# A change to a kernel

A Trainium2 kernel in raw Bass. Each change is traced through the code before it is run; then its result is given, and at the end why.

## The inputs

From the reference program:

~~~python
D_MODEL = 1024
BATCH = 1
SEQ = 1024
DEPTH = 1
DEC_BATCH = 8
DEC_SEQ = 4
PAST_LEN = 512
PAGE_SIZE = 128
HEAD_DIM = 64
MIX_W = D_MODEL
RW_W = MIX_W // 2
ATT_W = MIX_W - RW_W
RW_HEADS = RW_W // HEAD_DIM
ATT_HEADS = ATT_W // HEAD_DIM
IDX_HEADS = 4
IDX_DIM = 64
MAX_TOPK = 256
Q_BLOCK = 128
W_LORA = 64
A_LORA = 64
G_LORA = 128
GN_EPS = 64e-5
LN_EPS = 1e-5
D_FF = 11 * D_MODEL // 4
CONV_W = 3
NUM_BUCKETS = 32
MAX_DISTANCE = 128
DEEPNORM_ALPHA = (2 * DEPTH) ** 0.25
DEEPNORM_BETA = (8 * DEPTH) ** -0.25
SHIFT_COLS = 3 * RW_W + W_LORA + A_LORA + G_LORA
ATT_COLS = 3 * ATT_W + IDX_HEADS * IDX_DIM + IDX_DIM + IDX_HEADS
IN_COLS = SHIFT_COLS + ATT_COLS
kernel_name = 'rwkv7_dsa_hybrid_step'
~~~

The reference program's inputs, by name, type and shape:

~~~text
x_prompt: float32 [1, 1024, 1024]
x_sample: float32 [8, 4, 1024]
cache_k: float32 [1, 40, 128, 8, 64]
cache_v: float32 [1, 40, 128, 8, 64]
cache_kidx: float32 [1, 40, 128, 64]
page_table: int32 [8, 4]
state_wkv: float32 [1, 8, 8, 64, 64]
state_shift: float32 [1, 8, 1, 1792]
state_conv: float32 [1, 8, 2, 2816]
rel_bias: float32 [32, 8]
w_in: float32 [1, 1024, 3652]
shift_mu: float32 [1, 1792]
rw_w0: float32 [1, 512]
rw_w_up: float32 [1, 64, 512]
rw_a0: float32 [1, 512]
rw_a_up: float32 [1, 64, 512]
rw_g_up: float32 [1, 128, 512]
rw_k_k: float32 [1, 512]
rw_k_a: float32 [1, 512]
rw_r_k: float32 [1, 8, 64]
rw_gn_g: float32 [1, 512]
rw_gn_b: float32 [1, 512]
w_out: float32 [1, 1024, 1024]
ln1_g: float32 [1, 1024]
ln1_b: float32 [1, 1024]
ffn_w_up: float32 [1, 1024, 5632]
ffn_conv_w: float32 [1, 3, 2816]
ffn_conv_b: float32 [1, 2816]
ffn_w_down: float32 [1, 2816, 1024]
ln2_g: float32 [1, 1024]
ln2_b: float32 [1, 1024]
~~~

## The kernel

This version passes the check below. Parts that the changes do not touch are left out, as marked.

~~~python
import math
from contextlib import ExitStack
import numpy as np
import concourse.bass as bass
from concourse import mybir
F32 = mybir.dt.float32
F16 = mybir.dt.float16
I32 = mybir.dt.int32
U32 = mybir.dt.uint32
ALU = mybir.AluOpType
ACT = mybir.ActivationFunctionType
AX = mybir.AxisListType
P = 128
DM = 1024
# ... lines 15 to 18 left out
KT = DM // P
D = 64
H = 8
HP = H // 2
# ... lines 23 to 51 left out
G0 = CO0 + 1700
# ... lines 53 to 78 left out
FIRST_ITEM = {12: (("derive", 0),), 22: (("place", 0), ("lmix", 0)), 23: (("lmix", 1), ("lshift", 0)),
              24: (("lshift", 1), ("ltanh", 0), ("scale", 0, 0)), 25: (("ltanh", 1), ("scale", 0, 1), ("shift", 0, 0)),
              26: (("square", 0), ("scale", 0, 2), ("shift", 0, 1)), 27: (("ss", 0), ("ln", 0), ("shift", 0, 2)),
              28: (("norm", 0), ("gate", 0)), 29: (("scan", 0), ("exp", 0, 0), ("exp", 0, 1)), 30: (("km", 0), ("fin", 0, 0)),
              31: (("fin", 0, 1), ("fin", 0, 2))}
# ... lines 84 to 134 left out
            b.add(("index", j, k0, h), "act")
            if (n, h) == WI_STEP:
                b.add(("wi", 0), "act")
        if n in BIAS_STEPS:
            b.add(BIAS_STEPS[n], "act")
    for k in range(2):
        b.add(("sindex", k), "act")
    b.add(("row", SL_V, 0), "act")
    token_rows(SL_V, "act", 1, 0, lambda: [b.add(("sisum", k), "dve") for k in range(2)])
    token_rows(SL_V + 1, "act")
    for s in range(SL_Q, SL_RW + 6):
        cols(s)
    cols(SL_RW + 6, (0,))
    for kind, u in att_order():
        if kind == "col":
            b.add(("col", SL_RW + 6, 1, u), "act")
            b.last_of_slab[SL_RW + 6] = len(b.by) - 1
            continue
        if kind == "rw":
            rw_step_banks(b, *u)
            continue
        if kind[0] == "s":
            sample_banks(b, kind, u)
            continue
        j, hp = UNITS[u]
        if kind == "lg":
            for q in range(1 if j < 4 else 2):
                for h in (2 * hp, 2 * hp + 1):
                    b.add(("lg", j, h, q), "dve")
        if kind == "pt":
            for h in (2 * hp, 2 * hp + 1):
                for q in range(len(blocks4(j))):
                    b.add(("pt", j, h, q), pt_by(j, h, q))
        if kind == "av":
            b.add(("av", j, hp), "dve")
    rw_banks(b)
    late_banks(b, cols, token_rows)
    return b
def sample_banks(b, kind, g):
    if kind == "slogits":
        for k in (1, 0):
            b.add(("slg", g, k), "dve")
    if kind == "sprobs":
        for k in range(2):
            b.add(("spt", g, k), "act")
    if kind == "svalues":
        b.add(("sav", g), "act")
    if kind == "sheads":
        b.add(("sat", g), "act")
NI = 2 * HP
# ... lines 185 to 196 stand in the diff
             (2, "tl", 3): ("zx",), (2, "sm", 1): ("zwt",), (2, "am"): ("zws",), (2, "xi"): ("zy",), (2, "bv"): ("zst",), (2, "lp", 1): ("zcen",),
             (3, "bo"): ("zout",), (2, "gh"): ("zvar",), (2, "exp", 0): ("zrstd",), (3, "lx", 3): ("zfo",), (3, "tl", 1): ("zmxl",)}
RW_DRAIN = (
    ("lp", "b", 3), ("ch", "c", 1), ("rstd", "d"), ("ch", "c", 2), ("lx", "b", 3), ("ch", "c", 3), ("lp", "b", 4), ("ch", "c", 4), ("zg", "d"),
    ("fo", "d", 0), ("fo", "d", 1), ("fo", "d", 2), ("ch", "c", 5), ("lx", "b", 4), ("ch", "c", 6), ("lp", "b", 5), ("mxl", "d"), ("y", "c"),
    ("ch", "c", 7), ("lx", "b", 5), ("cen", "c"), ("wz", "b"), ("var", "c"), ("gh", "b"), ("ry", "b"), ("ch", "b", 0), ("rstd", "c"),
    ("ch", "b", 1), ("split", "", 0), ("ch", "b", 2), ("ch", "b", 3), ("ch", "b", 4), ("ch", "b", 5), ("ch", "b", 6), ("fo", "c", 0), ("fo", "c", 1),
    ("y", "b"), ("split", "", 1), ("zg", "c"), ("fo", "c", 2), ("cen", "b"), ("mxl", "c"), ("ch", "b", 7), ("out", "b", 0), ("var", "b"),
    ("out", "b", 1), ("rstd", "b"), ("zg", "b"), ("out", "b", 2), ("out", "b", 3), ("out", "b", 4), ("fo", "b", 0), ("fo", "b", 1),
    ("fo", "b", 2), ("mxl", "b"))
def rw_order():
    steps = []
    for k in range(1, NI + 1):
        items = {"p": k, "a": k - 1, "b": k - 2, "c": k - 3, "d": k - 4}
        for kind, who, *x in RW_PERIOD:
            if who == "z0":
                if k == 1:
                    steps.append((kind, 0))
                continue
            first = k == 1 and who == "a" and kind in ("fin", "norm", "exp", "km")
            if not 0 <= items[who] < NI or first:
                continue
            steps.append((kind, items[who], *x))
            steps += [(name, 0) for name in RW_SAMPLE.get((k, kind, *x), ())]
    first = [n for n, step in enumerate(RW_PERIOD) if step == RW_DRAIN[0]][0]
    items = {"a": NI, "b": NI - 1, "c": NI - 2, "d": NI - 3}
    for kind, who, *x in RW_PERIOD[:first]:
        if who in ("b", "c", "d"):
            steps.append((kind, items[who], *x))
    for kind, who, *x in RW_DRAIN:
        steps.append((kind, *x) if kind == "split" else (kind, items[who], *x))
    return steps
RW_BANKS = {
    "gate": (("zw", "act"), ("za", "act")), "ss": (("ss", "dve"),), "bo": (("bo", "dve"),), "bv": (("bv", "act"),),
    "am": (("am", 0, "act"), ("am", 1, "act")), "wz": (("wz", 0, "act"), ("wz", 1, "act")),
    "gh": (("gr", 0, "dve"), ("gr", 1, "dve"), ("h", 0, "dve"), ("h", 1, "dve")),
    "ry": (("y0", 0, "act"), ("y0", 1, "act")),
    "y": (("y", "dve"),), "cen": (("cen", "act"),), "var": (("var", "act"),), "zg": (("zg", "dve"),),
    "zgate": (("zzw", "dve"), ("zza", "dve"), ("zzg", "act")), "zsquare": (("zss", "dve"),), "zbo": (("zbo", "dve"),),
    "ztl": (("ztl", "act"),), "zsm": (("zsm", "dve"), ("zam", "dve")), "za2": (("za2", "act"), ("zbv", "act")),
    "zx": (("zx", "dve"),), "zwt": (("zwt", 0, "act"), ("zwt", 1, "act"), ("zz", "act")),
    "zws": (("zws", 0, "dve"), ("zws", 1, "dve")), "zy": (("zys", "act"), ("zyu", 0, "dve"), ("zyu", 1, "dve")),
    "zload": tuple(("zload", c, "act") for c in range(HP)), "zout": tuple(("zout", c, "act") for c in range(HP)),
    "zst": tuple(("zst", c, "dve") for c in range(HP)), "zcen": (("zcen", "act"),), "zvar": (("zvar", "act"),)}
def rw_step_banks(b, kind, i, *x):
    for name, *y, by in RW_BANKS.get(kind, ()):
        b.add((name, i, *y), by)
    if kind == "ch":
        b.add(("ch", i, *x), "dve")
    if kind == "tl":
        b.add(("tl", i, *x), "act")
    if kind == "sm":
        for h in range(2):
            b.add(("sm", i, *x, h), "dve")
    if kind == "lp":
# ... lines 252 to 254 left out
    if kind == "lx":
# ... lines 256 to 361 left out
    before, upto = j < t, j <= t
# ... lines 363 to 380 left out
def step_kernel(nc, i, o):
    ctx = ExitStack()
    with ctx:
# ... lines 384 to 387 left out
        def words(at, *shape):
            n = int(np.prod(shape))
            a = arena[:, at:at + n]
            if len(shape) == 2:
                return a.rearrange("p (a b) -> p a b", b=shape[1])
            if len(shape) == 3:
                return a.rearrange("p (a b c) -> p a b c", b=shape[1], c=shape[2])
            if len(shape) == 4:
                return a.rearrange("p (a b c d) -> p a b c d", b=shape[1], c=shape[2], d=shape[3])
            return a
# ... lines 398 to 405 left out
        MXH = [halves(MX0 + q * half, KT // 2, TOK) for q in range(2)]
        MXL = [halves(MX0 + q * half + half // 2, KT // 2, TOK) for q in range(2)]
# ... lines 408 to 410 left out
        UP0 = G0 + TOK * HSPILL
        HB = [G0 + TOK * h_slot(f) for f in range(FT)]
# ... lines 413 to 422 left out
        TF = [words(G0 + 4 * TH2 * q, 4, TH2) for q in range(3)]
        cursor = [CO0]
        def const(*shape):
            at = cursor[0]
            cursor[0] += int(np.prod(shape))
            assert cursor[0] <= G0
# ... lines 429 to 439 left out
        MU, W0, A0, KKP, KAP, RKP, GNG, GNB = (
# ... lines 441 to 453 left out
        QT = words(G0, HP, TOK)
        KTT = words(G0 + HP * TOK, HP, TOK)
        VT = words(G0 + 2 * HP * TOK, TQ + 1, H * D)
        IX0 = G0 + 2 * HP * TOK + (TQ + 1) * H * D
# ... lines 458 to 469 left out
        XF = words(G0, KT, TOK)
        OHT = words(G0 + KT * TOK, 3 * P)
        OHS = words(G0 + KT * TOK + 3 * P, NT, LS)
        RBI = words(G0 + KT * TOK + 3 * P + NT * LS, NT, H * NT)
        RBW = words(G0 + KT * TOK + 3 * P + NT * LS + NT * H * NT, H, P)
        BST = words(IX0, H, 3 * P)
        assert H * 3 * P <= NIX and KT * TOK + 3 * P + NT * LS + NT * H * NT + H * P <= IX0 - G0
        KIP = words(G0 + HP * TOK, NB // 2, PAST)
        QIB = words(G0 + HP * TOK + NB // 2 * PAST, NB // 2, 2 * NT * IH)
        SRL = words(G0 + HP * TOK + NB // 2 * PAST + P, LS)
# ... lines 480 to 510 left out
        freed = {"act": sem("freed_by_act"), "dve": sem("freed_by_dve")}
# ... lines 512 to 546 left out
        def emptied(eng, name):
            n = plan.number(name)
            eng.wait_ge(freed[plan.by[n]], plan.nth[n])
# ... lines 550 to 554 left out
        wkv_out, wkvs_out, rconsts_in, rawl_in, raw_in, zr_in, s_in, lowrank_in, mx_ready = (sem(n) for n in (
            "wkv_out", "wkvs_out", "rconsts_in", "rawl_in", "raw_in", "zr_in", "s_in", "lowrank_in", "mx_ready"))
# ... lines 557 to 667 left out
            if kind == "sheads" and g == 1:
                dve.wait_ge(aos_hi, 1)
                dve.scalar_tensor_tensor(MXL[1][:, :, T:TOK], AOS, XS, MXH[1][:, :, T:TOK], ALU.mult,
                                         ALU.subtract).then_inc(aos_lo, 1)
        def sample_queries(dve, link):
            dve.wait_ge(slab_lo, SL_OUT)
            link(dve.memset(QBD, 0.0))
            for hp in range(HP):
                for s2 in range(2):
                    s, h = slice(D * s2, D * s2 + D), 2 * hp + s2
                    last = dve.tensor_copy(QBD[s, :, hp, NT * h:NT * h + NT],
                                           QT[s, hp, T:TOK].rearrange("p (b t) -> p b t", t=NT))
            last.then_inc(qbd_ready, 1)
        def page_numbers(sp, r):
            at = [PG * (4 * (r % 2) + q) + g for q in range(4) for g in range(PG)]
            return [sp.value_load(PTB[0:1, n:n + 1], min_val=0, max_val=NPOOL - 1) for n in at]
        def load_pages(sp, r, q, pages):
            for g in range(PG):
                page = pages[PG * q + g]
                dst, cache = (SKB[q][:, g], i["kcache"]) if r < 2 else (SVB[q][:, g], i["vcache"])
                src = cache[bass.ds(page, 1)]
                src = src.rearrange("a p h s -> (a p) h s") if r < 2 else src.rearrange("a p n -> (a p) n")
                sp.dma_start(dst, src).then_inc(pages_in[q], 16)
        cursor = [WR0]
        def region(*shape):
            at = cursor[0]
            cursor[0] += int(np.prod(shape))
            return words(at, *shape)
        KS, RS, THA, SG = (region(HT) for _ in range(4))
        assert cursor[0] == WR0 + SW
        LOR = region(2, UC)
        KRB = region(3, HT)
        ONES2 = region(P)
        DCC = region(HP, 2 * TQ)
        assert cursor[0] <= WR0 + 3 * SW
        RAWL = words(cursor[0], 2, UC + 1)
        LL, E2, TM, TM2, KK = (region(HT) for _ in range(5))
        assert 2 * (UC + 1) <= 5 * HT
        RAW = region(3, HT + 1)
        VS, BE, GA = (region(HT) for _ in range(3))
        EX = region(8, C + 1)
        assert cursor[0] <= CO0
        KM = words(XT0 + 7680, HT)
        RESET = arena[:, XT0 + 7680 + HT:XT0 + 7680 + HT + HT // 2].bitcast(mybir.dt.bfloat16)
        assert 7680 + HT + HT // 2 <= KT * TOK
        WAUP = words(MX0 + half - 2 * TOK // 2, H * D)
        X1E = 5
        cursor[0] = G0 + X1E * DM
        YS, SQ, YC, RSTD, FO, GS, HD, RT = (region(HT) for _ in range(8))
        NORM = [(YS, SQ, YC, RSTD, FO)] * (NI - 1) + [tuple(words(XT0 + HT * n, HT) for n in range(5))]
# ... lines 718 to 724 stand in the diff
        ZTL = region(2, 3, D)
        assert cursor[0] <= END, cursor[0] - END
        SETS = (XT0, SET1)
        SM = [words(a, 8, 4, C) for a in SETS]
        TL = [words(a + 2048, 4, 3, P) for a in SETS]
        AM = [words(a + 3584, 8, C) for a in SETS]
        AL = [[words(a + 4096 + 512 * n, 8, C) for n in range(2)] for a in SETS]
        WZ = [words(a + 4096, 8, P) for a in SETS]
        TI = [words(a + 5120, 4, 2, C) for a in SETS]
        XI = [words(a + 5632, 8, C) for a in SETS]
        PP = [words(a + 6144, 2, 4, C // 2) for a in SETS]
        KB = [words(a + 6656, 8, 2, D) for a in SETS]
        GS3, HD3 = (a.rearrange("p (n i) -> p n i", i=D) for a in (GS, HD))
        RT3 = RT.rearrange("p (k t) -> p k t", t=P)
        cursor[0] = G0
        ZX = region(12, NS)
        ZE1, ZSQ, ZBE, ZGA, ZBON, ZGG, ZY, ZYC, ZRS, ZFO = (region(HP, NS) for _ in range(10))
        ZKR = region(HP, 2, NS)
        ZSM = region(2, 4, NS)
        ZAMS, ZIN, ZA2, ZXI = (region(2, NS) for _ in range(4))
        ZKB = region(2, 2, D)
        ZWT = region(2, 2, NS)
        ZZ = region(2, D)
        assert cursor[0] <= G0 + X1E * DM - 2048
        XZ = words(G0 + X1E * DM - 2048, HP, NB // 2, P)
        ZUE, ZVE = (words(G0 + X1E * DM - 2048 + 1024 * k, 2, NB * D) for k in range(2))
        SZ = words(G0 + X1E * DM, HP, NB * D)
        cursor[0] = SET1
        ZR, ZP = (region(12, NS) for _ in range(2))
        ZA = region(8, NS)
        ZLL, ZE2, ZE3, ZN, ZKK, ZKM = (region(HP, NS) for _ in range(6))
        ZRES = arena[:, cursor[0]:cursor[0] + HP * NS // 2].bitcast(mybir.dt.bfloat16)
        assert cursor[0] + HP * NS // 2 <= SET1 + 7680
        def rcon(name, *shape):
            at, n = RCONST_AT[name]
            a = RC[:, at:at + n]
            return a.rearrange("p (a b) -> p a b", b=shape[1]) if len(shape) == 2 else a
        MSM, ML, EYE2 = rcon("msm"), rcon("ml", 5, C), rcon("eye2")
        CEN, ZMSK, ZAM, EYE32, BSEL = (rcon(n) for n in ("cen", "zmsk", "zam", "eye32", "bsel"))
        BOTH = (slice(0, D), slice(D, P))
        flat = lambda a: a.rearrange("p a b -> p (a b)")
        per_entry = lambda a: a.rearrange("p (b i) -> p b i", i=D)
        kr_pair = lambda i: KRB[:, 0:2 + i % 2:1 + i % 2, :]
        def changed(a, l):
            return a.rearrange("p (n x m) -> p n x m", x=2, m=1 << l)[:, :, 1, :]
        def sampled(a):
            return a[:, T:UC].rearrange("p (b x) -> p b x", x=NT + 1)[:, :, 1:]
        def rw_raw_dma(sp, i):
            c, g = divmod(i, 2)
            for n, t in enumerate((c, 4 + c, 8 + c)):
                if g == 0:
                    sp.dma_start(RAW[:, n, 1:HT + 1], prw[t, :, 0:HT]).then_inc(raw_in, 16)
                else:
                    sp.dma_start(RAW[:, n, :], prw[t, :, HT - 1:T]).then_inc(raw_in, 16)
        def rw_first_sync(sp):
            emptied(sp, ("sat", 1))
            sp.wait_ge(aos_lo, 1)
            sp.wait_ge(outs_done, 16 * outs[0])
            sp.wait_ge(v_out, 32)
            for n in range(2):
                sp.dma_start(RAWL[:, n, 1:T + 1], prw[12 + n, :, 0:T]).then_inc(rawl_in, 16)
                sp.dma_start(RAWL[:, n, T + 1:UC + 1].rearrange("p (b x) -> p b x", x=NT + 1)[:, :, 1:],
                             prw[12 + n, :, T:TOK].rearrange("p (b t) -> p b t", t=NT)).then_inc(rawl_in, 16)
            rw_raw_dma(sp, 0)
            sp.dma_start(WAUP[0:D, :], i["w_up"]).then_inc(lowrank_in, 16)
            sp.dma_start(WAUP[D:P, :], i["a_up"]).then_inc(lowrank_in, 16)
            at, n = RCONST_AT["ones2"]
            sp.dma_start(ONES2, i["rconsts"][:, at:at + n]).then_inc(ones2_in, 16)
            sp.wait_ge(shifted, 3)
            rw_raw_dma(sp, 1)
        def rw_sync(sp, load_slab):
            sp.wait_ge(heads_lo, len(UNITS))
            n = RCONST_AT["msm"][1]
            sp.dma_start(RC[:, 0:n], i["rconsts"][:, 0:n]).then_inc(masks_in, 16)
            sp.dma_start(ZR, prw[0:12, :, T:TOK].rearrange("t p n -> p t n")).then_inc(zr_in, 16)
            sp.dma_start(GUP, i["g_up"]).then_inc(gup_in, 16)
            sp.dma_start(RC[:, n:], i["rconsts"][:, n:]).then_inc(rconsts_in, 16)
            state = lambda a, c, k, h: a[c].rearrange("(b k h o) i j -> k h (o i) b j", b=NB // 2, k=2, h=2)[k, h]
            for c in range(HP):
                for k, h in ((k, h) for k in range(2) for h in range(2)):
                    sp.dma_start(XZ[BOTH[k], c, :, D * h:D * h + D], state(i["wkv"], c, k, h)).then_inc(s_in, 16)
            def resid_tile(t):
                sp.dma_start(X1[:, t, :], i["x"][P * t:P * t + P]).then_inc(resid_in, 16)
            for n in range(2, NI):
                sp.wait_ge(shifted, 3 * n)
                rw_raw_dma(sp, n)
                if n == 3:
                    emptied(sp, ("zout", 0, HP - 1))
                    for c in range(HP):
                        for k, h in ((k, h) for k in range(2) for h in range(2)):
                            sp.dma_start(state(o["wkv_s"], c, k, h), XZ[BOTH[k], c, :, D * h:D * h + D]).then_inc(wkvs_out, 16)
                if n == 4:
                    sp.wait_ge(wkvs_out, 16 * 4 * HP)
                    sp.wait_ge(z_done, 1)
                if 4 <= n < NI:
                    sp.wait_ge(filled, plan.number(("y0", n - 3, 1)) + 1)
                    resid_tile(n - 4)
                if n >= 5 and n % 2 == 1:
                    c = (n - 5) // 2
                    emptied(sp, ("ch", 2 * c + 1, 7))
                    sp.dma_start(o["wkv_p"][c], ST[:, 2 * TQ, :]).then_inc(wkv_out, 16)
            sp.wait_ge(p_done, NI)
            emptied(sp, ("bo", NI - 1))
            sp.wait_ge(filled, plan.number(("y0", NI - 2, 1)) + 1)
            load_slab(SL_OUT)
            emptied(sp, ("x", NI - 1, 1, 1))
# ... lines 831 to 836 stand in the diff
                emptied(sp, ("ch", 2 * c + 1, 7))
                sp.dma_start(o["wkv_p"][c], ST[:, 2 * TQ, :]).then_inc(wkv_out, 16)
        def rw_tensor(pe, mm, out_halves):
            low = {"zw": (BOTH[0], 0, WAUP), "za": (BOTH[1], 0, WAUP), "zg": (slice(0, P), 1, GUP)}
            def low_rank(i, name):
                (s, q, up), c = low[name], i // 2
                b = open_bank(pe, (name, i))
                mm(b[:, :], up[s, P * c:P * c + P], LOR[s, q, HT * (i % 2):HT * (i % 2) + HT], True, True).then_inc(filled, 1)
            def gate(i):
                if i == 0:
                    pe.wait_ge(lowrank_in, 32)
                    pe.wait_ge(lor_ready, 2)
                low_rank(i, "zw")
                low_rank(i, "za")
            def channel_sums(name, i, lhs, rhs, n=HT):
                b = open_bank(pe, (name, i))
                mm(b[:, 0:n], lhs, rhs, True, True).then_inc(filled, 1)
            def ss(i):
                if i == 0:
                    pe.wait_ge(ones2_in, 16)
                pe.wait_ge(sq_ready, i + 1)
                channel_sums("ss", i, ONES2, TM)
            def bo(i):
                pe.wait_ge(rk_ready, i + 1)
                channel_sums("bo", i, ONES2, TM)
            def tl(i, blk):
                if blk == 0:
                    pe.wait_ge(p_done, i + 1)
                b = open_bank(pe, ("tl", i, blk))
                for n, a in enumerate((KRB[:, 0, :], VS, BE, GA)):
                    last = nc.tensor.transpose(b[:, P * n:P * n + P], a[:, P * blk:P * blk + P], IDN)
                last.then_inc(filled, 1)
            def score_products(i, bp):
                bs = [open_bank(pe, ("sm", i, bp, h)) for h in range(2)]
                for k in range(2):
                    for m in range(2):
                        t = slice(P * (2 * bp + k) + C * m, P * (2 * bp + k) + C * m + C)
                        for a, c0 in ((BE, 0), (GA, 2 * C)):
                            for h in range(2):
                                last = mm(bs[h][BOTH[m], 4 * C * k + c0:4 * C * k + c0 + 2 * C], a[BOTH[h], t],
                                          kr_pair(i)[BOTH[h], :, t], True, True)
                                if (k, m, c0) == (1, 1, 2 * C):
                                    last.then_inc(filled, 1)
            def am(i):
                bs = [open_bank(pe, ("am", i, h)) for h in range(2)]
                for k in range(4):
                    for m in range(2):
                        t = slice(P * k + C * m, P * k + C * m + C)
                        for h in range(2):
                            last = mm(bs[h][BOTH[m], C * k:C * k + C], KRB[BOTH[h], 0, t], BE[BOTH[h], t], True, True)
# ... lines 887 to 889 left out
            def bv(i):
                sm, tlq = SM[i % 2], TL[i % 2]
                if i == 0:
                    pe.wait_ge(rconsts_in, 16)
                emptied(pe, ("tl", i, 3))
                emptied(pe, ("sm", i, 1, 1))
                b = open_bank(pe, ("bv", i))
                for n, (k, h) in enumerate(units):
                    for s in BOTH:
                        last = mm(b[s, D * n:D * n + D], sm[s, n, 2, :], tlq[s, k, 0, D * h:D * h + D], True, True)
# ... lines 900 to 936 left out
            def wz(i):
                x, kb = XI[i % 2], KB[i % 2]
                emptied(pe, ("bv", i))
# ... lines 940 to 974 left out
            def ry(i):
                w, t, sm = WZ[i % 2], TL[i % 2], SM[i % 2]
                bs = [open_bank(pe, ("y0", i, m)) for m in range(2)]
                for k in range(4):
                    for h in range(2):
                        for m in range(2):
                            mm(bs[m][BOTH[h], C * k:C * k + C], t[BOTH[m], k, 0, D * h:D * h + D], sm[BOTH[m], 4 * h + k, 3, :],
                               True, False)
                    for h in range(2):
                        for m in range(2):
                            last = mm(bs[m][BOTH[h], C * k:C * k + C], w[BOTH[m], 4 * h + k, D:P], sm[BOTH[m], 4 * h + k, 1, :],
# ... lines 986 to 988 left out
            def ch(i, n):
# ... lines 990 to 993 left out
                else:
                    emptied(pe, ("ch", i, n - 1) if n else ("ch", i - 1, 7))
                b = open_bank(pe, ("ch", i, n))
# ... lines 997 to 999 left out
            def y(i):
                emptied(pe, ("gr", i, 1))
                emptied(pe, ("ch", i, 6))
# ... lines 1003 to 1014 left out
            def zg(i):
                low_rank(i, "zg")
# ... lines 1017 to 1021 left out
            def zgate(_):
                pe.wait_ge(gup_in, 16)
                for name in ("zw", "za", "zg"):
# ... lines 1025 to 1152 left out
            steps = {"gate": gate, "ss": ss, "bo": bo, "tl": tl, "sm": score_products, "am": am, "bv": bv, "lp": level_products,
                     "lx": level_update, "wz": wz, "gh": gh, "ry": ry, "ch": ch, "y": y, "cen": cen, "var": var, "zg": zg, "out": out,
                     "zgate": zgate, "zsquare": zsquare, "zbo": zbo, "ztl": ztl, "zsm": zsm, "za2": za2, "zx": zx, "zwt": zwt,
# ... lines 1156 to 1160 left out
        def rw_scalar(act, link, split):
# ... lines 1162 to 1173 left out
            def scale(i, n):
                c = i // 2
                dst, slot, tile = ((KS, 1, 4 + c), (RS, 0, c), (VS, 2, 8 + c))[n]
# ... lines 1177 to 1180 left out
                if n == 2 and i:
                    act.wait_ge(filled, plan.number(("tl", i - 1, 3)) + 1)
                act.activation(dst, RAW[:, slot, 1:HT + 1], ACT.Copy, scale=OMMU[:, tile:tile + 1]).then_inc(scaled, 1)
# ... lines 1184 to 1191 left out
            def square(i):
                act.wait_ge(shifted, 3 * i + 1)
                if i:
                    act.wait_ge(filled, plan.number(("bo", i - 1)) + 1)
# ... lines 1196 to 1203 left out
            def ln(i):
                emptied(act, ("ss", i))
# ... lines 1206 to 1208 left out
            def tl(i, blk):
# ... lines 1210 to 1213 left out
                b = wait_job(act, ("tl", i, blk))
# ... lines 1215 to 1220 left out
            def bv(i):
                b = wait_job(act, ("bv", i))
# ... lines 1223 to 1239 left out
            def cen(i):
                if i:
                    emptied(act, ("zg", i - 1))
# ... lines 1243 to 1251 left out
            def fo(i, n):
                if n < 2:
                    return
                emptied(act, ("zg", i))
                act.activation(MXH[0][:, i // 2, HT * (i % 2):HT * (i % 2) + HT], NORM[i][4], ACT.Copy, scale=XS).then_inc(fo_hi, 1)
            def zgate(_):
# ... lines 1258 to 1314 left out
            steps = {"lmix": lmix, "ltanh": ltanh, "scale": scale, "gate": gate, "square": square, "exp": exp, "ln": ln, "norm": norm, "tl": tl, "am": am, "bv": bv,
                     "lp": level_products, "wz": wz, "ry": ry, "cen": cen, "var": var, "rstd": rstd, "fo": fo,
                     "zgate": zgate, "zexp": zexp, "zln": zln, "split": wsplit, "ztl": ztl, "za2": za2, "zwt": zwt,
                     "zy": zy, "zcen": zcen, "zvar": zvar, "zrstd": zrstd, "zfo": zfo, "zload": zload, "zout": zout}
            def step(kind, *at):
                if kind in steps:
                    steps[kind](*at)
            return step
        def rw_vector(dve, link):
            def derive(_):
                dve.tensor_scalar(OMMU, MU, -1.0, 1.0, ALU.mult, ALU.add)
                dve.tensor_scalar(W0H, W0, 0.5, None, ALU.mult)
                dve.tensor_scalar(A0H, A0, 0.5, None, ALU.mult)
                dve.tensor_scalar(KAPH, KAP, 0.5, None, ALU.mult)
                dve.tensor_scalar(OMKAH, KAP, -0.5, 1.0, ALU.mult, ALU.add)
                dve.memset(GNEPS, GN_EPS).then_inc(derived_ready, 1)
                link(dve.memset(RESET, 1.0))
                link(dve.memset(RESET[:, 0:HT:C], 0.0))
            def place(_):
                dve.wait_ge(rawl_in, 64)
                dve.memset(EX[:, :, 0:1], 1.0)
                for n in range(2):
                    dve.memset(RAWL[:, n, 0:1], 0.0)
                    last = dve.tensor_copy(RAWL[:, n, T + 1:UC + 1:NT + 1], SSH[:, 12 + n, :])
                last.then_inc(state_placed, 1)
            def lshift(n):
                r = RAWL[:, n, :]
                dve.wait_ge(state_placed, 1)
                dve.wait_ge(lor_scaled, n + 1)
                dve.scalar_tensor_tensor(LOR[:, n, :], r[:, 0:UC], MU[:, 12 + n:13 + n], LOR[:, n, :], ALU.mult,
                                         ALU.add).then_inc(lor_shifted, 1)
            def ltanh(n):
                if n == 1:
                    dve.wait_ge(lor_tanh, 1)
                    dve.tensor_scalar(LOR[:, 1, :], LOR[:, 1, :], 0.5, 0.5, ALU.mult, ALU.add).then_inc(lor_ready, 1)
            def shift(i, n):
                c = i // 2
                dst, slot, tile = ((KS, 1, 4 + c), (RS, 0, c), (VS, 2, 8 + c))[n]
                if n == 0 and i % 2 == 0:
                    link(dve.memset(RAW[:, :, 0:1], 0.0))
                dve.wait_ge(scaled, 3 * i + n + 1)
                dve.scalar_tensor_tensor(dst, RAW[:, slot, 0:HT], MU[:, tile:tile + 1], dst, ALU.mult, ALU.add).then_inc(shifted, 1)
            def ss(i):
                b = wait_job(dve, ("ss", i))
                dve.tensor_scalar(TM2, b[:, :], 1e-24, None, ALU.max).then_inc(freed["dve"], 1)
            def scan(i):
                dve.wait_ge(gates_ready, i + 1)
                dve.tensor_tensor_scan(LL, RESET, SG, 0.0, ALU.mult, ALU.add).then_inc(ll_ready, 1)
            def km(i):
                c = slice(i // 2, i // 2 + 1)
                emptied(dve, ("za", i))
                dve.wait_ge(shifted, 3 * i + 3)
                link(dve.tensor_scalar(KM, THA, KAPH[:, c], OMKAH[:, c], ALU.mult, ALU.add))
                link(dve.tensor_tensor(KM, KM, KS, ALU.mult))
# ... lines 1369 to 1375 stand in the diff
                v3 = lambda a: a.rearrange("p (n t) -> p n t", t=C)
                if n == 0:
                    dve.wait_ge(norm_ready, i + 1)
                    dve.wait_ge(exp_ready, i + 1)
                    if i:
                        dve.wait_ge(filled, plan.number(("am", i - 1, 1)) + 1)
                    dve.scalar_tensor_tensor(KK, KS, KKP[:, c:c + 1], TM2, ALU.mult, ALU.mult)
                    link(dve.tensor_tensor(GA, KM, E2, ALU.mult))
                if n == 1:
                    if i >= 2:
                        emptied(dve, ("gr", i - 2, 1))
                    dve.scalar_tensor_tensor(BE, THA, 1.0, KK, ALU.add, ALU.mult)
                    link(dve.tensor_tensor(v3(KRB[:, 1 + i % 2, :]), v3(RS), e1, ALU.mult))
                if n == 2:
                    dve.tensor_tensor(v3(KRB[:, 0, :]), v3(KK), e3, ALU.mult)
                    dve.tensor_copy(DCC[:, c, 8 * g:8 * g + 8], EX[:, :, C])
                    dve.scalar_tensor_tensor(BE, BE, 0.5, E2, ALU.mult, ALU.mult).then_inc(p_done, 1)
            def score_products(i, bp):
                if (i, bp) == (0, 0):
                    dve.wait_ge(masks_in, 16)
                for h in range(2):
                    b = wait_job(dve, ("sm", i, bp, h))
                    u = 4 * h + 2 * bp
                    dve.tensor_tensor(SM[i % 2][:, u:u + 2, :, :].rearrange("p u a b -> p u (a b)"),
                                      b.rearrange("p (u n) -> p u n", u=2), bc(MSM, 2), ALU.mult).then_inc(freed["dve"], 1)
            def xi(i):
                x = XI[i % 2]
                if i == 0:
                    dve.wait_ge(rconsts_in, 16)
                emptied(dve, ("sm", i, 1, 1))
                dve.tensor_tensor(x, bc(EYE2, 8), SM[i % 2][:, :, 0, :], ALU.add).then_inc(xi_ready, 1)
            def level_update(i, l):
                m = 1 << l
                if l == 1:
                    dve.wait_ge(xi_ready, i + 1)
                for e in range(2):
                    own = XI[i % 2][:, e:8:2, :].rearrange("p w (n x m) -> p w n x m", x=2, m=m)[:, :, :, 1, :]
                    b = wait_job(dve, ("x", i, l, e))
                    new = b[:, 0:4 * 32].rearrange("p (w n m) -> p w n m", w=4, m=m)
                    dve.tensor_tensor(own, own, new, ALU.subtract).then_inc(freed["dve"], 1)
            def gh(i):
                c, g = divmod(i, 2)
                r0 = KRB[:, 1 + i % 2, :].rearrange("p (k t) -> p k t", t=P)
                for m in range(2):
                    b = wait_job(dve, ("gr", i, m)).rearrange("p (k x) -> p k x", x=2 * C)
                    dve.tensor_tensor(GS3[:, m:8:2], b[:, :, C:2 * C], bc(EYE2, 4), ALU.add)
                    dve.tensor_tensor(RT3[:, :, C * m:C * m + C], b[:, :, 0:C], r0[:, :, C * m:C * m + C],
                                      ALU.add).then_inc(freed["dve"], 1)
                if i:
                    emptied(dve, ("ch", i - 1, 7))
                for m in range(2):
                    b = wait_job(dve, ("h", i, m))
                    dve.tensor_tensor(HD3[:, m:8:2], b[:, 0:256].rearrange("p (a b) -> p a b", b=D),
                                      bcl(DCC[:, c, 8 * g + m:8 * g + 8:2], D), ALU.mult).then_inc(freed["dve"], 1)
                if g == 0:
                    dve.memset(ST[:, 0, :], 0.0).then_inc(st0_ready, 1)
            def ch(i, n):
                c, g = divmod(i, 2)
                if n == 0:
                    emptied(dve, ("h", i, 1))
                if (g, n) == (1, 7) and c:
                    dve.wait_ge(wkv_out, 16 * c)
                b = wait_job(dve, ("ch", i, n))
                dve.scalar_tensor_tensor(ST[:, 8 * g + n + 1, :], b[:, 0:D], DCC[:, c, 8 * g + n:8 * g + n + 1], HD3[:, n, :], ALU.mult,
                                         ALU.add).then_inc(freed["dve"], 1)
            def y(i):
                emptied(dve, ("y0", i, 1))
                if i == 0:
                    emptied(dve, ("zout", 0, HP - 1))
                b = wait_job(dve, ("y", i))
                dve.tensor_tensor(NORM[i][0], b[:, :], Y0.rearrange("p a b c -> p (a b c)"), ALU.add).then_inc(freed["dve"], 1)
            def fo(i, n):
                c = slice(i // 2, i // 2 + 1)
                _, _, YC, RSTD, FO = NORM[i]
                if n == 0:
# ... lines 1451 to 1457 stand in the diff
            def mxl(i):
                t = slice(HT * (i % 2), HT * (i % 2) + HT)
                if i == 4:
                    dve.wait_ge(filled, plan.number(("za", NI - 1)) + 1)
                dve.wait_ge(fo_hi, i + 1)
                link(dve.scalar_tensor_tensor(MXL[0][:, i // 2, t], NORM[i][4], XS, MXH[0][:, i // 2, t], ALU.mult, ALU.subtract))
            wide = lambda a: bcl(a, NS)
            ZR4, ZP4 = (a.rearrange("p t (b x) -> p t b x", x=NT) for a in (ZR, ZP))
            RZ, KZ, VZ = ZX[:, 0:4], ZX[:, 4:8], ZX[:, 8:12]
            def zshift(_):
                link(dve.memset(ZRES, 1.0))
                link(dve.memset(ZRES[:, 0:HP * NS:NT], 0.0))
                dve.wait_ge(zr_in, 16)
                for k in range(1, NT):
                    dve.tensor_copy(ZP4[:, :, :, k], ZR4[:, :, :, k - 1])
                link(dve.tensor_copy(ZP4[:, :, :, 0], SSH[:, 0:12, :]))
                link(dve.tensor_tensor(ZP, ZP, ZR, ALU.subtract))
                link(dve.tensor_tensor(ZP, ZP, wide(MU[:, 0:12]), ALU.mult))
                link(dve.tensor_tensor(ZX, ZP, ZR, ALU.add))
            def zgate(_):
                b = wait_job(dve, ("zzw", 0))
                dve.tensor_tensor(ZA[:, 0:4], b[:, 0:P].rearrange("p (c t) -> p c t", t=NS), wide(W0), ALU.add).then_inc(freed["dve"], 1)
                b = wait_job(dve, ("zza", 0))
                dve.tensor_tensor(ZA[:, 4:8], b[:, 0:P].rearrange("p (c t) -> p c t", t=NS), wide(A0), ALU.add).then_inc(freed["dve"], 1)
            def zscan(_):
                dve.wait_ge(zg_ready, 1)
                link(dve.tensor_tensor_scan(flat(ZLL), ZRES, flat(ZA[:, 0:4]), 0.0, ALU.mult, ALU.add))
                dve.tensor_tensor(ZE3, ZLL, ZA[:, 0:4], ALU.subtract).then_inc(zll_ready, 1)
                link(dve.tensor_tensor(ZKK, KZ, wide(KKP), ALU.mult))
                dve.tensor_tensor(ZSQ, ZKK, ZKK, ALU.mult).then_inc(zsq_ready, 1)
            def zsquare(_):
                b = wait_job(dve, ("zss", 0))
                dve.tensor_scalar(flat(ZN), b[:, 0:P], 1e-24, None, ALU.max).then_inc(freed["dve"], 1)
            def zkm(_):
                link(dve.tensor_tensor(ZKM, ZA[:, 4:8], wide(KAP), ALU.mult))
                link(dve.tensor_tensor(ZKM, ZKM, wide(OMKA), ALU.add))
                dve.tensor_tensor(ZSQ, RZ, wide(RKP), ALU.mult)
                link(dve.tensor_tensor(ZKM, ZKM, KZ, ALU.mult))
                dve.tensor_tensor(ZSQ, ZSQ, ZKM, ALU.mult).then_inc(zrk_ready, 1)
            def zbo(_):
                b = wait_job(dve, ("zbo", 0))
                dve.tensor_tensor(ZBON, b[:, 0:P].rearrange("p (c t) -> p c t", t=NS), VZ, ALU.mult).then_inc(freed["dve"], 1)
            def zfin(_):
                dve.wait_ge(zexp_ready, 1)
                link(dve.tensor_tensor(ZKK, ZKK, ZN, ALU.mult))
                link(dve.tensor_tensor(ZBE, ZKK, ZA[:, 4:8], ALU.mult))
                dve.tensor_tensor(ZKR[:, :, 0, :], ZKK, ZE3, ALU.mult)
                dve.tensor_tensor(ZKR[:, :, 1, :], RZ, ZE1, ALU.mult)
                dve.tensor_tensor(ZBE, ZBE, ZE2, ALU.mult)
                dve.tensor_tensor(ZGA, ZKM, ZE2, ALU.mult).then_inc(zp_done, 1)
# ... lines 1508 to 1544 left out
            def zfo(_):
                dve.wait_ge(zr_ready, 1)
                link(dve.tensor_tensor(ZFO, ZYC, ZRS, ALU.mult))
                link(dve.tensor_tensor(ZFO, ZFO, wide(GNG), ALU.mult))
# ... lines 1549 to 1555 left out
            steps = {"derive": derive, "place": place, "lshift": lshift, "ltanh": ltanh, "shift": shift, "ss": ss, "scan": scan, "km": km, "bon": bon, "fin": fin, "sm": score_products, "xi": xi,
                     "lx": level_update, "gh": gh, "ch": ch, "y": y, "fo": fo, "mxl": mxl, "zshift": zshift, "zgate": zgate,
# ... lines 1558 to 1563 left out
        def rw_gpsimd(pool, split):
# ... lines 1565 to 1579 left out
            def wsplit(n):
                if n == 1:
                    emptied(pool, ("y", NI - 1))
# ... lines 1583 to 1588 left out
            steps = {"am": am, "lp": level_products, "split": wsplit, "zwt": zwt}
# ... lines 1590 to 1593 left out
        X1 = words(G0, TQ + 1, DM)
        LN1P = words(G0 + (TQ + 1) * DM, 2, DM)
        PARTO = words(G0 + (TQ + 3) * DM, 2, SLAB)
# ... lines 1597 to 1606 left out
        Y2 = words(XT0, TQ, DM)
        Y2S = words(UB0, DM)
        LN2P = words(UB0 + DM, 2, DM)
        PARTD = words(UB0 + 3 * DM, 2, SLAB)
        assert (TQ + 3) * DM + 2 * SLAB <= UB0 - G0 and 3 * DM + 2 * SLAB <= 4 * UPW
        assert UB0 + 4 * UPW + 2 * TOK + FT * 2 * (NB + 1) + 24 <= END and (HSPILL - 8) * TOK <= UB0 - UP0
        x1d = nc.dram_tensor("x1d", [TOK, DM], F32, kind="Internal").ap()
# ... lines 1614 to 1635 left out
        def late_sync(sp, load_slab):
            emptied(sp, ("ch", NI - 1, 7))
            sp.dma_start(X1[:, X1E:TQ, :], i["x"][P * X1E:T].rearrange("(t p) n -> p t n", p=P)).then_inc(resid_in, 16)
            sp.dma_start(X1[0:NS, TQ, :], i["x"][T:TOK]).then_inc(resid_in, 16)
            load_slab(SL_OUT + 2)
            sp.dma_start(LN1P.rearrange("p a b -> p (a b)"), i["ln1"].broadcast_to([P, 2 * DM])).then_inc(ln1_in, 16)
# ... lines 1642 to 1667 left out
            sp.dma_start(LN2P.rearrange("p a b -> p (a b)"), i["ln2"].broadcast_to([P, 2 * DM])).then_inc(ln2_in, 16)
# ... lines 1669 to 1676 left out
        def late_tensor(pe, mm, rows, cols, sample_part, sample_sum, token_rows, out_halves):
            pe.wait_ge(mx_ready, 1)
            mxl, mxh = (lambda k: MXL[k // 4][:, k % 4]), (lambda k: MXH[k // 4][:, k % 4])
            out_halves(SL_OUT, range(0, 4), range(OUT_EARLY))
            token_rows(SL_OUT, mxl, mxh, PARTO[:, 0, :], OUT_EARLY)
            rows(SL_OUT + 1, mxl, mxh, ts=(0,))
            token_rows(SL_OUT + 1, mxl, mxh, PARTO[:, 1, :])
            for kind, t in ln1_order():
                if kind == "part":
                    sample_part(SL_OUT + 2, mxl, mxh)
                    sample_part(SL_OUT + 3, mxl, mxh)
# ... lines 1688 to 1696 left out
                if kind == "row":
                    rows(SL_OUT + 2, mxl, mxh, ts=(t,))
                    rows(SL_OUT + 3, mxl, mxh, ts=(t,))
# ... lines 1700 to 1922 left out
        def layer_norm(dve, link, x, done, par):
            tn = x.shape[0]
            dve.bn_stats(LNS[0:tn, 0:6], x[:, 0:DM // 2])
            link(dve.bn_stats(LNS[0:tn, 6:12], x[:, DM // 2:DM]))
# ... lines 1927 to 1932 left out
        def late_vector(dve, link):
            dve.wait_ge(resid_in, 16 * X1E)
# ... lines 1935 to 1944 left out
            for n, first in ((0, OUT_EARLY), (1, 1)):
# ... lines 1946 to 1948 left out
                dve.wait_ge(resid_in, 16 * (X1E + 2))
# ... lines 1950 to 2123 left out
            dve.wait_ge(resid_in, 16 * (X1E + 4))
# ... lines 2125 to 2454 left out
            def link(ins):
                chain[0] += 1
                ins.then_inc(act_chain, 1)
                act.wait_ge(act_chain, chain[0])
# ... lines 2459 to 2586 left out
            def link(ins):
                chain[0] += 1
                ins.then_inc(dve_chain, 1)
                dve.wait_ge(dve_chain, chain[0])
# ... lines 2591 to 2817 left out
def lay_out(v):
    w = {k: np.asarray(a) for k, a in v.items()}
    x = np.concatenate([w["x_prompt"][0], w["x_sample"].reshape(NS, DM)])
# ... lines 2821 to 2869 left out
OUTS = {"kt": (P, HP, TOK), "kit": (D, TOK), "v": (TOK, H * D), "prw": (RWT, P, TOK), "wkv_p": (HP, P, D), "wkv_s": (HP, P, 8, D),
        "y": (TOK, DM), "conv": (P, FT, 2 * (NB + 1))}
def assemble(got):
# ... lines 2873 to 2877 left out
    out = (got["y"][None, :T], got["y"][T:].reshape(NB, NT, DM),
# ... lines 2879 to 2896 left out
~~~

## The check

Each version is built for the chip and then run in the instruction-level simulator with its race detector on. The run must end, and the outputs must be finite and agree with the reference within bounds. A version can fail by a data race, a semaphore race, a deadlock, NaN or inf, wrong values, a read of memory that it has not written, or a refusal by the build. The simulator fills memory that was never written with NaN and refuses most reads of bytes that still belong to an earlier tile.

## Change 1, to the kernel above

~~~diff
--- before.py
+++ after.py
@@ -185,12 +185,11 @@
 HT = T // 2
 RW_PERIOD = (
     ("exp", "a", 1), ("lp", "b", 3), ("norm", "a"), ("km", "a"), ("ch", "c", 1), ("rstd", "d"), ("lx", "b", 3), ("fin", "a", 0),
-    ("ch", "c", 2), ("lp", "b", 4), ("zg", "d"), ("bo", "a"), ("fin", "a", 1), ("fin", "a", 2),
-    ("fo", "d", 0), ("fo", "d", 1), ("fo", "d", 2), ("bon", "a"), ("scale", "p", 0), ("ch", "c", 3),
-    ("tl", "a", 0), ("tl", "a", 1), ("lx", "b", 4), ("shift", "p", 0), ("mxl", "d"), ("scale", "p", 1), ("ch", "c", 4), ("tl", "a", 2),
-    ("tl", "a", 3), ("lp", "b", 5), ("shift", "p", 1), ("sm", "a", 0), ("ch", "c", 5), ("zshift", "z0"), ("sm", "a", 1), ("lx", "b", 5),
+    ("ch", "c", 2), ("lp", "b", 4), ("bo", "a"), ("fin", "a", 1), ("fin", "a", 2), ("bon", "a"), ("scale", "p", 0), ("ch", "c", 3),
+    ("tl", "a", 0), ("tl", "a", 1), ("lx", "b", 4), ("shift", "p", 0), ("scale", "p", 1), ("ch", "c", 4), ("tl", "a", 2),
+    ("tl", "a", 3), ("zg", "d"), ("lp", "b", 5), ("shift", "p", 1), ("fo", "d", 0), ("fo", "d", 1), ("fo", "d", 2), ("sm", "a", 0), ("ch", "c", 5), ("zshift", "z0"), ("sm", "a", 1), ("lx", "b", 5),
     ("am", "a"), ("scale", "p", 2), ("shift", "p", 2), ("gate", "p"), ("ch", "c", 6), ("wz", "b"), ("xi", "a"), ("square", "p"),
-    ("zgate", "z0"), ("bv", "a"), ("y", "c"), ("ch", "c", 7), ("lp", "a", 1), ("ss", "p"),
+    ("zgate", "z0"), ("bv", "a"), ("mxl", "d"), ("y", "c"), ("ch", "c", 7), ("lp", "a", 1), ("ss", "p"),
     ("ln", "p"), ("cen", "c"), ("lx", "a", 1), ("zscan", "z0"), ("scan", "p"), ("gh", "b"), ("var", "c"),
     ("lp", "a", 2), ("zsquare", "z0"), ("zln", "z0"), ("exp", "p", 0), ("ry", "b"), ("ch", "b", 0), ("lx", "a", 2), ("zkm", "z0"))
 RW_SAMPLE = {(2, "lp", 3): ("zexp", "zbo"), (2, "lx", 3): ("zfin",), (2, "bo"): ("ztl",), (2, "bon"): ("zsm",), (2, "fin", 2): ("zload",), (2, "tl", 1): ("za2",),
@@ -718,7 +717,8 @@
         SET1 = cursor[0]
         cursor[0] += 7680
         ST = region(2 * TQ + 1, D)
-        BON = region(3, HT)
+        BON3 = region(3, HT)
+        BON = [(BON3[:, 0, :], BON3[:, 1, :], BON3[:, 2, :], words(G0 + (X1E - 1) * DM, HT))[i % 4] for i in range(NI)]
         Y0 = region(4, 2, C)
         RC = region(N_RCONST)
         GUP = region(H * D)
@@ -831,6 +831,7 @@
             sp.wait_ge(filled, plan.number(("x", NI - 1, 3, 1)) + 1)
             load_slab(SL_OUT + 1)
             emptied(sp, ("x", NI - 1, 2, 1))
+            emptied(sp, ("zg", NI - 1))
             for t in range(NI - 4, X1E):
                 resid_tile(t)
             for c in range(2, HP):
@@ -1369,7 +1370,9 @@
                 dve.scalar_tensor_tensor(TM, RS, RKP[:, c], KM, ALU.mult, ALU.mult).then_inc(rk_ready, 1)
             def bon(i):
                 b = wait_job(dve, ("bo", i))
-                dve.tensor_tensor(BON[:, i % 3, :], b[:, :], VS, ALU.mult).then_inc(freed["dve"], 1)
+                if i == 3:
+                    dve.wait_ge(wkvs_out, 16 * 4 * HP)
+                dve.tensor_tensor(BON[i], b[:, :], VS, ALU.mult).then_inc(freed["dve"], 1)
             def fin(i, n):
                 c, g = divmod(i, 2)
                 e1, e3 = EX[:, :, 1:C + 1], EX[:, :, 0:C]
@@ -1451,7 +1454,7 @@
                     dve.wait_ge(rstd_ready, i + 1)
                     link(dve.tensor_tensor(FO, YC, RSTD, ALU.mult))
                 if n == 1:
-                    link(dve.scalar_tensor_tensor(FO, FO, GNG[:, c], BON[:, i % 3, :], ALU.mult, ALU.add))
+                    link(dve.scalar_tensor_tensor(FO, FO, GNG[:, c], BON[i], ALU.mult, ALU.add))
                 if n == 2:
                     b = wait_job(dve, ("zg", i))
                     dve.scalar_tensor_tensor(FO, FO, GNB[:, c], b[:, :], ALU.add, ALU.mult).then_inc(freed["dve"], 1)
~~~

### Trace

1. The diff in order, without judgement:
 - `RW_PERIOD`: `("zg","d")` and the three `("fo","d",n)` move past `bon`, `tl` and `shift p 1`. `("mxl","d")` moves to just before `("y","c")`. This touches the bank order and the `filled`/`freed` counts taken from the plan.
 - `BON`: it becomes a list of eight views, namely three slots in `BON3` and a fourth at `words(G0 + (X1E - 1) * DM, HT)`.
 - `rw_sync`: a new `emptied(sp, ("zg", NI - 1))` stands before `resid_tile(t)` and the last `wkv_out` loop.
 - `bon(i)`: at `i == 3` DVE now waits for `wkvs_out` at 16*4*HP, and the write goes to `BON[i]`.
 - `fo(i, 1)`: it reads `BON[i]`.

2. Period order. `rw_order` gives p=k, a=k-1, b=k-2, c=k-3, d=k-4, with NI = 8. At k=4 the old order ran fo(0) before bon(3), so three slots were enough. The new order runs bon(3) (a) and then fo(0) (d). Is any slot rewritten while live? With four slots, bon(4) at k=5 reuses slot 0, last read by fo(0,1) at k=4. Bon(7) at k=8 reuses slot 3, last read by fo(3,1) at k=7. Both accesses are on DVE with a whole period between them, and the read carries `link`, whose `dve.wait_ge(dve_chain, chain[0])` orders it. This closes.

3. Does the later zg/fo/mxl disturb `NORM`? For items 0..6 the five buffers are shared. Y(c) writes `NORM[i][0]`, cen(c) waits for `emptied(act, ("zg", i - 1))`, and zg(d), fo(d) and mxl(d) all still precede y(c) and cen(c). At k=5, for example, mxl(1) reads FO, then y(2) writes YS. `rstd d` remains ahead of fo(d). The wait in mxl(4) on `("za", NI - 1)` falls at k=8, while gate(7) falls at k=7. No cycle arises here.

4. Addresses of the fourth slot: 4*1024 = 4096, so it covers words G0+4096 to G0+4608. `XZ` starts at G0+5120-2048 = G0+3072. With HP=4, NB//2=4 and P=128 it has 2048 words, ending at G0+5120. The slot is therefore `XZ[:, 2]`, and it also lies in ZVE (from G0+4096) and in X1 tile 4 (G0+4096 to G0+5120). Tiles 0..3, loaded in the `n` loop, end at G0+4096 and miss it.

5. Is bon(3) ordered after the XZ stores? SP issues the 16 stores at n=3, each `then_inc(wkvs_out, 16)`, for a total of 256. The wait is 16*4*4 = 256, the full count. The Trainium skill's DMA page says that only the full increment shows the data has landed, so the reads of XZ are over. The stores themselves follow `emptied(sp, ("zout", 0, HP - 1))`.

6. Can the wait at bon(3) stall for ever? SP at n=3 needs `shifted` 9, which the shifts of items 0..2 meet by the end of k=2, and it needs zout, which `RW_SAMPLE` places at (3,"bo"). Bon(3) runs at k=4. Neither condition depends on bon(3). This wait closes.

7. X1 tile 4 against BON[7]. Bon(7) writes at k=8, and fo(7,1) reads in the drain. The load of tile 4 (`range(NI - 4, X1E)` = {4}) now follows `emptied(sp, ("zg", 7))`. `RW_BANKS` gives `"zg": (("zg", "dve"),)`, and fo(7,2) frees that bank after the linked read in fo(7,1). The data ordering is sound.

8. What else stands behind the new SP wait? SP executes in its written order, so after it come `resid_tile(4)` and then:
 `for c in range(2, HP): emptied(sp, ("ch", 2 * c + 1, 7))`, `sp.dma_start(o["wkv_p"][c], ...).then_inc(wkv_out, 16)`.
 The earlier stores sit in the `n` loop under `n >= 5 and n % 2 == 1`: n=5 gives c=0 and n=7 gives c=1. Before the new wait, `wkv_out` can therefore reach only 32. C=2 and c=3 come after it.

9. Who waits for `wkv_out`? In DVE's `ch(i, n)`: `if (g, n) == (1, 7) and c: dve.wait_ge(wkv_out, 16 * c)`. By hand:
 - i=3: c=1, needs 16, supplied by n=5.
 - i=5: c=2, needs 32, supplied by n=7.
 - i=7: c=3, g=1, needs 48, which takes the c=2 store.
 
10. Does DVE reach fo(7,2) before or after ch(7,7)? The drain sets b = NI-1 = 7. `RW_DRAIN` has `("ch", "b", 7)`, then the `out` steps, `var`, `rstd`, `("zg", "b")`, and only later `("fo", "b", 0)`, `("fo", "b", 1)`, `("fo", "b", 2)`. Both `ch` and `fo` are DVE steps. Fo(7,2) is therefore issued behind the wait inside ch(7,7).

11. Following the chain:
 - DVE in ch(7,7) waits for `wkv_out` >= 48 with the count at 32.
 - The missing 16 come from SP's store of c=2.
 - SP stands at `emptied(sp, ("zg", 7))`, waiting for `freed["dve"]` to reach the nth of zg(7).
 - That increment is made by fo(7,2), behind ch(7,7) on DVE.
 
12. Could another increment satisfy either side? `freed["dve"]` is counted in plan order, and zg(7) comes after ch(7,7) among the DVE-freed banks. Its nth therefore cannot be reached while DVE is held before freeing ch(7,7). `wkv_out` is raised only by the stores printed in `rw_sync`. In the old text the last SP wait before the c=2 store was `emptied(sp, ("x", NI - 1, 2, 1))`. The drain has no `x` step at level 2 for item 7, since `lx a 2` at k=8 lies before it, so that wait did not depend on ch(7,7). The cycle is new and does not depend on timing. The body that drives the DVE steps is left out, but the plan and the engines use the same step list.

13. Weighing: slot reuse, the XZ overlap and the tile 4 overlap are all ordered. The one fault is the SP wait placed ahead of the c=2 `wkv_p` store. SP waits for zg(7), while DVE needs that store before it can get to zg(7). The cycle occurs on every schedule near the end of the recurrence, before any output comparison. The forecast is a deadlock.

Verdict before the run: it deadlocks (chance of passing: 3 in 100).

### Result

The version deadlocked.

~~~text
DeadlockException: Deadlock detected!
simulate(): machine quiescent with 53 timeline(s) still parked — deadlock:
  core 0 I-1213: parked on SemWait { wait: SyncWait { sync_type: semaphore, id: 121, ant_name: Some("freed_by_dve"), wait_mode: sem_ge_imm, wait_value: Some(425), wait_reg: None }, receive_overhead_ns: 0 }
  core 0 I-18716: parked on SemWait { wait: SyncWait { sync_type: semaphore, id: 121, ant_name: Some("freed_by_dve"), wait_mode: sem_ge_imm, wait_value: Some(425), wait_reg: None }, receive_overhead_ns: 8 }
  core 0 I-22152: parked on SemWait { wait: SyncWait { sync_type: semaphore, id: 161, ant_name: Some("wkv_out"), wait_mode: sem_ge_imm, wait_value: Some(48), wait_reg: None }, receive_overhead_ns: 11 }
  core 0 I-24371: parked on SemWait { wait: SyncWait { sync_type: semaphore, id: 117, ant_name: Some("slab_scaled"), wait_mode: sem_ge_imm, wait_value: Some(18), wait_reg: None }, receive_overhead_ns: 35 }
[cut]
~~~

## Trying a fix

Steps 8 to 11 found it. `wkv_out` 48 is DVE's wait in `ch(7,7)`, whose third store SP withholds; the two waits for `freed_by_dve` 425 are likely for `zg(7)`, SP's among them. Only the drain's tile 4 load needs that wait, so both belong behind the `wkv_p` stores.

~~~diff
--- before.py
+++ after.py
@@ -832,10 +832,10 @@
             load_slab(SL_OUT + 1)
             emptied(sp, ("x", NI - 1, 2, 1))
+            for c in range(2, HP):
+                emptied(sp, ("ch", 2 * c + 1, 7))
+                sp.dma_start(o["wkv_p"][c], ST[:, 2 * TQ, :]).then_inc(wkv_out, 16)
             emptied(sp, ("zg", NI - 1))
             for t in range(NI - 4, X1E):
                 resid_tile(t)
-            for c in range(2, HP):
-                emptied(sp, ("ch", 2 * c + 1, 7))
-                sp.dma_start(o["wkv_p"][c], ST[:, 2 * TQ, :]).then_inc(wkv_out, 16)
         def rw_tensor(pe, mm, out_halves):
             low = {"zw": (BOTH[0], 0, WAUP), "za": (BOTH[1], 0, WAUP), "zg": (slice(0, P), 1, GUP)}
~~~

SP now issues the c=2 store after only `ch(5,7)`, so `wkv_out` reaches 48, DVE passes `ch(7,7)` and later frees `zg(7)`. Tile 4 is still loaded after BON[7] is read, and still ahead of the other `resid_in` increments of `late_sync`. The risk is that a left-out `out` step needs a load that `late_sync` issues, or that the reordered period hides another race; both look unlikely, since the drain steps seem to use slabs loaded earlier. Chance of passing: 87 in 100.

The patched version failed with a semaphore race.

~~~text
SemaphoreRace: DVE (I-22166) waits for semaphore $224 resid_in >= 80, which can be met by SP (I-1217) (incremented it to 80) and also by SP (I-1220) (incremented it to 112): on hardware the wait may pass after either.
~~~

### A second try, on top of the first

The deadlock is gone: the wait that the first patch moved now closes, and a fault that the patch itself opened shows. DVE waits for `resid_in` >= 80, which is `16 * X1E`, five tiles. I-1217 brings the count to 80, so it is tile 4. Next come the two loads at the head of `late_sync`, with 16 each: 96 and 112, so I-1220 is the `X1[0:NS, TQ, :]` load. Only `emptied(sp, ("ch", NI - 1, 7))` stands before them, already met by then, and it says nothing of tile 4's completion. Before the patch tile 4 preceded the c=2 store, and DVE's wait for 48 in `ch(7,7)` likely supplied the order. Now SP must see tile 4 complete before it issues the later loads. A wait at 80 behind the tile loop supplies that and keeps the stores first.

~~~diff
--- before.py
+++ after.py
@@ -838,4 +838,5 @@
             for t in range(NI - 4, X1E):
                 resid_tile(t)
+            sp.wait_ge(resid_in, 16 * X1E)
         def rw_tensor(pe, mm, out_halves):
             low = {"zw": (BOTH[0], 0, WAUP), "za": (BOTH[1], 0, WAUP), "zg": (slice(0, P), 1, GUP)}
~~~

The count of 80 is exactly tiles 0 to 4, four from the `n` loop and one from the drain, all issued by SP ahead of the new wait, so it must end. The loads that raise `resid_in` to 96 and 112 then follow every increment that DVE's wait counts, and cannot meet it early. SP's own wait precedes them too. What remains is a race elsewhere among left-out late steps that leaned on the old order; the detector named only this one. Chance of passing: 88 in 100.

The patched version passed the check.

The pass confirms both hunks together: the deadlock and the `resid_in` race are gone. The patched version was not run on a chip. It cures both faults; tile 4 loads later, and the loads of `late_sync` wait for it. The new wait could also open `late_sync`. Two phrases of the first forecast are wrong. "after only `ch(5,7)`" omits the waits on banks x(7, 2, 1) and x(7, 3, 1). "still ahead" held for issue, not completion. That forecast guessed at left-out `out` steps.

## Why change 1 failed

The deciding rule comes from the code: an engine meets its waits in program order. Before the change, all of `BON` lay in `region(3, HT)`, so tile 4 needed no wait for `zg(7)`. A chip with the same waits would hang too (not run).

The race that the first patch opened has its own rule. An increment that a wait does not count is safe when it is ordered after the wait or after the increments that the wait counted; issue order on SP gives neither.

The trace in hindsight. The forecast was right, and by the real cause. Steps 8 to 11 decided it. Step 2 is false in "a whole period between them": fo(0, 1) stands after bon in period 4 and bon(4) early in period 5, so less than one period separates them; the slot reuse is still ordered on DVE. The message does not name the engines behind the two parks on 425. Step 1 is false in one detail: `("zg", "d")` moves past `bon` and `tl` but still stands before `("shift", "p", 1)`; of the moved zg and fo steps, the three `fo` steps alone pass it. Step 10 is loose in one detail: of the five `out` steps listed before `("zg", "b")`, only `out` 0 and 1 stand there, while 2 to 4 follow it; `fo` still comes after `("ch", "b", 7)`. Step 12 is false in naming `emptied(sp, ("x", NI - 1, 2, 1))` as the last SP wait before the c=2 store: the loop's own `emptied(sp, ("ch", 2 * c + 1, 7))` stands between them. For c=2 that is bank ch(5, 7), freed before `ch(7, 7)`, so the conclusion holds. Step 12's claims that `wkv_out` has no other increment and that the plan and the engines share one step list rested partly on left-out lines; the deadlock fits both. The trace did not look at what else the place of the tile 4 load ordered. The race on `resid_in` appeared once that load moved behind the stores, and the patched version closes it.

To carry over. When a wait is added to an in-order queue to protect a reused buffer, list every later increment on that queue and check that the awaited instruction does not itself stand behind a wait for one of them. When a transfer is then moved on that queue, check again that each wait which counts it is still kept apart from the later increments of the same semaphore.
